# A change to a kernel

A Trainium2 kernel in Tile. Each change is traced through the code before it is run; then its result is given, and at the end why.

## The inputs

From the reference program:

~~~python
D_MODEL = 2048
BATCH = 1
SEQ = 512
DEPTH = 1
CHUNK = 64
N_MIXERS = 2
EPS = 1e-6
SSM_EXPAND = 2
D_INNER = SSM_EXPAND * D_MODEL
SSM_HEADDIM = 64
SSM_HEADS = D_INNER // SSM_HEADDIM
SSM_GROUPS = 8
SSM_HEADS_PER_GROUP = SSM_HEADS // SSM_GROUPS
SSM_STATE = 128
SSM_CONV = 4
SSD_CHUNK = CHUNK
CONV_DIM = D_INNER + 2 * SSM_GROUPS * SSM_STATE
SSM_IN = D_INNER + CONV_DIM + SSM_HEADS
DT_MIN = 1e-3
DT_MAX = 1e-1
POOL_EXPAND = 2
D_POOL = POOL_EXPAND * D_MODEL
POOL_WINDOWS = (2, 4, 8, 16)
POOL_GROUPS = len(POOL_WINDOWS)
POOL_GROUP_DIM = D_POOL // POOL_GROUPS
kernel_name = "hybrid_ssd_multiscale_pool_trunk"
_drawn_inputs = setup_inputs
def setup_inputs(seed: int = 0) -> dict:
    key = jax.random.key(seed)
    ks = jax.random.split(key, 20)
    n_a = (DEPTH + N_MIXERS - 1) // N_MIXERS
    n_b = DEPTH // N_MIXERS
    f32 = jnp.float32
    x = jax.random.normal(ks[0], (BATCH, SEQ, D_MODEL), f32)
    ln_g = 1.0 + 0.05 * jax.random.normal(ks[1], (DEPTH, D_MODEL), f32)
    final_g = 1.0 + 0.05 * jax.random.normal(ks[2], (D_MODEL,), f32)
    ssm_w_in = jax.random.normal(ks[3], (n_a, D_MODEL, SSM_IN), f32) * D_MODEL ** -0.5
    ssm_conv_w = jax.random.normal(ks[4], (n_a, SSM_CONV, CONV_DIM), f32) * SSM_CONV ** -0.5
    ssm_conv_b = 0.01 * jax.random.normal(ks[5], (n_a, CONV_DIM), f32)
    u_dt = jax.random.uniform(ks[6], (n_a, SSM_HEADS), f32)
    dt0 = jnp.exp(u_dt * (np.log(DT_MAX) - np.log(DT_MIN)) + np.log(DT_MIN))
    ssm_dt_bias = dt0 + jnp.log(-jnp.expm1(-dt0))
    ssm_a_log = jnp.log(jax.random.uniform(ks[7], (n_a, SSM_HEADS), f32, 1.0, 16.0))
    ssm_d = 1.0 + 0.1 * jax.random.normal(ks[8], (n_a, SSM_HEADS), f32)
    ssm_norm_g = 1.0 + 0.05 * jax.random.normal(ks[9], (n_a, D_INNER), f32)
    ssm_w_out = jax.random.normal(ks[10], (n_a, D_INNER, D_MODEL), f32) * D_INNER ** -0.5
    pool_w_in = jax.random.normal(ks[11], (n_b, D_MODEL, 2 * D_POOL), f32) * D_MODEL ** -0.5
    pool_w_group = jax.random.normal(ks[12], (n_b, POOL_GROUPS, POOL_GROUP_DIM, POOL_GROUP_DIM), f32) * POOL_GROUP_DIM ** -0.5
    pool_scale = 1.0 + 0.1 * jax.random.normal(ks[13], (n_b, D_POOL), f32)
    pool_w_out = jax.random.normal(ks[14], (n_b, D_POOL, D_MODEL), f32) * D_POOL ** -0.5
    return {"x": x, "ln_g": ln_g, "final_g": final_g,
            "ssm_w_in": ssm_w_in, "ssm_conv_w": ssm_conv_w, "ssm_conv_b": ssm_conv_b,
            "ssm_dt_bias": ssm_dt_bias, "ssm_a_log": ssm_a_log, "ssm_d": ssm_d,
            "ssm_norm_g": ssm_norm_g, "ssm_w_out": ssm_w_out,
            "pool_w_in": pool_w_in, "pool_w_group": pool_w_group,
            "pool_scale": pool_scale, "pool_w_out": pool_w_out}
def setup_inputs(seed=0):
    import zlib
    import numpy as np
    out = dict(_drawn_inputs(seed))
    spreads = {}
    factors = {'ssm_conv_b': 5.767}
    for name, (base, spread) in spreads.items():
        noise = np.random.default_rng([zlib.crc32(name.encode()), seed]).standard_normal(out[name].shape)
        drawn = base * np.exp(spread * noise) if base else spread * noise
        out[name] = __import__('jax').numpy.asarray(drawn.astype(out[name].dtype))
    for name, factor in factors.items():
        out[name] = (out[name] * factor).astype(out[name].dtype)
    return out
~~~

## The kernel

This version passes the check below. Parts that the changes do not touch are left out, as marked.

~~~python
from contextlib import ExitStack
import numpy as np
import concourse.bass as bass
import concourse.tile as tile
from concourse import mybir
from concourse._compat import with_exitstack
from concourse.masks import make_identity
F32 = mybir.dt.float32
F32R = mybir.dt.float32r
AF = mybir.ActivationFunctionType
ALU = mybir.AluOpType
MANUAL = {mybir.EngineType.PE, mybir.EngineType.SP, mybir.EngineType.Pool}
P = 128
L = 512
DM = 2048
KT = DM // P
DI = 4096
G = 8
H = 64
HD = 64
NC = L // P
UPG = 4
NU = G * UPG
EPS = 1e-6
KH = KT // 2
LH = L // 2
@with_exitstack
def mamba_layer(ctx: ExitStack, tc: tile.TileContext, d: dict, out: bass.AP):
    nc = tc.nc
    V, S, T, Q = nc.vector, nc.scalar, nc.tensor, nc.gpsimd
    sl = slice(None)
    ctx.enter_context(tc.manual_schedule(engines=MANUAL))
    urgent = tc.high_priority
    const = ctx.enter_context(tc.tile_pool(name="const", bufs=1))
    wp = ctx.enter_context(tc.tile_pool(name="wp", bufs=3))
    dram = ctx.enter_context(tc.tile_pool(name="dram", bufs=1, space=bass.MemoryType.DRAM))
    def psum(name, bufs):
        return tc.tile_pool(name=name, bufs=bufs, space=bass.MemoryType.PSUM)
    ps_mm = ctx.enter_context(psum("ps_mm", 2))
    ph1 = ExitStack()
    sp = ph1.enter_context(tc.tile_pool(name="ssd", bufs=1))
    phx = ExitStack()
    xp = phx.enter_context(tc.tile_pool(name="xhat", bufs=1, side="right"))
# ... lines 44 to 48 left out
    lng = const.tile([P, KT], F32, name="lng")
    S.dma_start(lng, d["lng"])
    one = const.tile([P, 1], F32, name="one")
    V.memset(one, 1.0)
    S.activation(one, one, AF.Identity)
    par = const.tile([P, 48 * 5 + 2 * NU], F32, name="par")
# ... lines 55 to 58 left out
    dab = const.tile([P, 2 * H], F32, name="dab")
    dtb, expa = dab[:, 0:H], dab[:, H:2 * H]
    RB = {"ra": 3, "rb": 1, "rc": 2}
    def load_piece(src, shape, name="ra"):
        raw = wp.tile(shape, F32, name=name, bufs=RB[name])
        nc.sync.dma_start(raw, src)
        return raw
    def split_piece(raw, shape, pool, names=("hi", "lo"), bufs=None):
        hi = pool.tile(shape, F32R, name=names[0], bufs=bufs)
        lo = pool.tile(shape, F32R, name=names[1], bufs=bufs)
        S.copy(out=hi, in_=raw)
        V.tensor_tensor(out=lo, in0=raw, in1=hi, op=ALU.subtract)
        return hi, lo
    def rsqrt_small(dst, ssq, pool, n, width, tag, bufs=1):
        v = pool.tile([P, width], F32, name=f"{tag}_v", bufs=bufs)
        V.tensor_scalar(out=v, in0=ssq, scalar1=1.0 / n, scalar2=EPS, op0=ALU.mult, op1=ALU.add)
        r = pool.tile([P, width], F32, name=f"{tag}_r", bufs=bufs)
        S.activation(r, v, AF.Sqrt)
        V.reciprocal(r, r)
        t = pool.tile([P, width], F32, name=f"{tag}_t", bufs=bufs)
        V.tensor_tensor(out=t, in0=r, in1=r, op=ALU.mult)
        V.tensor_tensor(out=t, in0=t, in1=v, op=ALU.mult)
        V.tensor_scalar(out=t, in0=t, scalar1=-0.5, scalar2=1.5, op0=ALU.mult, op1=ALU.add)
        V.tensor_tensor(out=dst, in0=r, in1=t, op=ALU.mult)
    yscr = [dram.tile([P, UPG, L], F32, name=f"yscr{g}") for g in range(G)]
    cscr = dram.tile([H, L], F32, name="cscr")
    escr = dram.tile([H, 2 * P], F32, name="escr")
    NPL = 8
# ... lines 87 to 92 left out
    quads = seq[NPL // 2:]
    tile_of = {"z": 0, "x": 32, "B": 64, "C": 72}
    QS = 28
    at = {s: i * KT for i, s in enumerate(plain)}
# ... lines 97 to 99 left out
    END = NPL * KT + len(quads) * QS
    WSH = [P, 8, P]
    OSH = [P, 2, L]
    def every(*pairs):
        return [(s, pairs) for s in range(4)]
# ... lines 105 to 107 left out
    def n_pieces(blk):
        return sum(len(pairs) for _, pairs in blk) if type(blk) is list else 0
    QSH = [P, 4, LH]
    base = [END]
# ... lines 112 to 114 left out
    def wo_src(p, s):
        return d["wo"][p // 2, s, :, p % 2 * 2:p % 2 * 2 + 2, :]
# ... lines 117 to 119 left out
    def w_half(s, half):
        kind, i = s
        return d["wi"][tile_of[kind] + i, :, half * 8:half * 8 + 8, :]
    def get_piece(n):
        if n < 2 * NPL and n not in pieces:
            pieces[n] = split_piece(load_piece(w_half(plain[n // 2], n % 2), WSH, rtag[n % 4]), WSH, wp)
    def get_out(n, name="ra"):
        if n < len(wo_order) and n not in opieces:
            opieces[n] = split_piece(load_piece(wo_src(*wo_order[n]), OSH, name), OSH,
                                     *((op, ("oh", "ol")) if n % 4 == 3 else (wp,)))
    xh = xp.tile([P, KT, L], F32R, name="xh")
    xl = xp.tile([P, KT, L], F32R, name="xl")
    SSH = [P, 4, LH]
    xr = sp.tile([P, L + 3], F32, name="xr")
    def load_x(k2):
        raw = xp.tile([P, 2, L], F32, name=f"s{k2}")
        n = 2 if k2 else 1
        for j in range(0, 2, n):
            nc.sync.dma_start(raw[:, j:j + n, :], d["xT"][:, 2 * k2 + j:2 * k2 + j + n, :])
        return raw
    def split_x(k2, raw):
        for j in range(2):
            k = 2 * k2 + j
            S.activation(xh[:, k, :], raw[:, j, :], AF.Identity, scale=lng[:, k:k + 1])
            V.scalar_tensor_tensor(out=xl[:, k, :], in0=raw[:, j, :], scalar=lng[:, k:k + 1],
                                   in1=xh[:, k, :].bitcast(F32), op0=ALU.mult, op1=ALU.subtract)
    sx = const.tile([P, L], F32, name="sx")
    ssq = const.tile([P, 2 * NC], F32, name="ssq")
    def square_x(i):
        raw = xp.tile([P, DM // 2], F32, name=f"s{8 + i % 4}")
        nc.sync.dma_start(raw, d["x"][i // 2 * P:(i // 2 + 1) * P, (i % 2) * (DM // 2):(i % 2 + 1) * (DM // 2)])
        S.activation(raw, raw, AF.Square, accum_out=ssq[:, i:i + 1])
    def mm_k(ps, w, k8, k):
        hi, lo = w
        T.matmul(ps, hi[:, k8, :], xh[:, k, :], start=k == 0, stop=False)
        T.matmul(ps, hi[:, k8, :], xl[:, k, :], start=False, stop=False)
        T.matmul(ps, lo[:, k8, :], xh[:, k, :], start=False, stop=k == KT - 1)
    ps_bc = [ps_yo.tile([P, L], F32, name="yo"), ps_yd.tile([P, L], F32, name="yd")]
    w0, raws, xraw, dts = {}, {}, {}, {}
    def bc_raw(t, half):
        raws[t, half] = wp.tile(WSH, F32, name=rtag[2 * half + t], bufs=RB[rtag[2 * half + t]])
        names, bufs = (("h1h", "h1l"), 1) if t and half else (("hi", "lo"), None)
        w0[t, half] = [wp.tile(WSH, F32R, name=n, bufs=bufs) for n in names]
    def bc_load(t, half, c):
        nc.sync.dma_start(raws[t, half][:, c, :], w_half(plain[t], half)[:, c, :])
    def bc_split(t, half, c):
        raw, (hi, lo) = raws[t, half], w0[t, half]
        S.copy(out=hi[:, c, :], in_=raw[:, c, :])
        V.tensor_tensor(out=lo[:, c, :], in0=raw[:, c, :], in1=hi[:, c, :], op=ALU.subtract)
    q0, q1 = slice(0, 4), slice(4, 8)
# ... lines 170 to 178 left out
    for k in range(KT):
# ... lines 180 to 206 left out
        if k == 10:
            nc.sync.dma_start(par, d["par"])
            get_piece(4)
            wd = xp.tile([P, KT, HD], F32, name="s0")
# ... lines 211 to 216 left out
    ident = const.tile([P, P], F32, name="ident")
    make_identity(nc, ident)
    mask = const.tile([P, 3, P], F32, name="mask")
# ... lines 220 to 224 left out
    ones = const.tile([P, P], F32, name="ones")
    Q.memset(ones, 1.0)
    Q.memset(xr[:, 0:3], 0.0)
    rtok = const.tile([P, NC], F32, name="rtok")
    rbc = const.tile([P, L], F32, name="rbc")
    def x_norm():
        st4 = const.tile([P, NC], F32, name="st4")
        V.tensor_tensor(out=st4, in0=ssq[:, 0::2], in1=ssq[:, 1::2], op=ALU.add)
        rsqrt_small(rtok, st4, const, DM, NC, "rx")
        diag = sp.tile([P, NC, P], F32, name="z", bufs=2)
        for c in range(NC):
            V.tensor_scalar(out=diag[:, c, :], in0=ident, scalar1=rtok[:, c:c + 1], scalar2=None, op0=ALU.mult)
        def rest():
            prb = ps_tr.tile([P, L], F32, name="tr")
            for c in range(NC):
                T.matmul(prb[:, c * P:(c + 1) * P], ones, diag[:, c, :], start=True, stop=True)
            V.tensor_copy(out=rbc, in_=prb)
        return rest
    dt = const.tile([P, NC, H], F32, name="dt")
    cs = const.tile([P, NC, H], F32, name="cs")
    nwl = const.tile([P, NC, H], F32, name="nwl")
    win = const.tile([P, 2, H], F32, name="win")
    dts["raw"] = wd
    def dt_load():
        wd = dts["raw"]
        wa = [sp.tile([P, KT // 2, P], F32R, name=n) for n in ("csb", "m")]
        for i in range(2):
            c = slice(i * 8, i * 8 + 8)
            S.copy(out=wa[i][:, :, 0:H], in_=wd[:, c, :])
            V.tensor_tensor(out=wa[i][:, :, H:P], in0=wd[:, c, :], in1=wa[i][:, :, 0:H], op=ALU.subtract)
        dts["w"] = wa
    def dt_mm():
        ps = ps_tr.tile([P, L], F32, name="tr")
        for k in range(KT):
            w = dts["w"][k // 8][:, k % 8, :]
            T.matmul(ps, w, xh[:, k, :], start=k == 0, stop=False)
            T.matmul(ps, w, xl[:, k, :], start=False, stop=k == KT - 1)
        dr = sp.tile([P, L], F32, name="sn")
        with urgent():
            V.tensor_tensor(out=dr, in0=ps, in1=rbc, op=ALU.mult)
        dts["r"] = dr
    def dt_softplus():
        pt = ps_tr.tile([P, NC, P], F32, name="tr")
        for c in range(NC):
            T.transpose(pt[:, c, :], dts["r"][:, c * P:(c + 1) * P], ident)
        t0 = sp.tile([P, NC, H], F32, name="z", bufs=2)
        t1 = sp.tile([P, NC, H], F32, name="bt", bufs=2)
        t2 = sp.tile([P, NC, H], F32, name="z", bufs=2)
        with urgent():
            V.tensor_tensor(out=t0, in0=pt[:, :, 0:H], in1=dtb.unsqueeze(1).to_broadcast([P, NC, H]), op=ALU.add)
            V.tensor_tensor(out=t0, in0=pt[:, :, H:P], in1=t0, op=ALU.add)
        V.scalar_tensor_tensor(out=t1, in0=t0, scalar=-1.0, in1=t0, op0=ALU.mult, op1=ALU.max)
        S.activation(t1, t1, AF.Exp, scale=-1.0)
        V.tensor_scalar(out=t2, in0=t1, scalar1=2.0, scalar2=None, op0=ALU.add)
        V.reciprocal(t2, t2)
        V.tensor_tensor(out=t1, in0=t1, in1=t2, op=ALU.mult)
        V.tensor_tensor(out=t2, in0=t1, in1=t1, op=ALU.mult)
        q = sp.tile([P, NC, H], F32, name="bt", bufs=2)
        V.tensor_scalar(out=q, in0=t2, scalar1=1.0 / 17, scalar2=None, op0=ALU.mult)
        for n in (15, 13, 11, 9, 7, 5, 3):
            V.scalar_tensor_tensor(out=q, in0=q, scalar=1.0 / n, in1=t2, op0=ALU.add, op1=ALU.mult)
        V.scalar_tensor_tensor(out=q, in0=q, scalar=1.0, in1=t1, op0=ALU.add, op1=ALU.mult)
        V.tensor_scalar(out=t0, in0=t0, scalar1=0.0, scalar2=None, op0=ALU.max)
        V.scalar_tensor_tensor(out=dt, in0=q, scalar=2.0, in1=t0, op0=ALU.mult, op1=ALU.add)
        S.activation(expa, expa, AF.Exp)
        V.scalar_tensor_tensor(out=t1, in0=dt, scalar=-1.0, in1=expa.unsqueeze(1).to_broadcast([P, NC, H]),
                               op0=ALU.mult, op1=ALU.mult)
        dts["a"] = t1
    def dt_sums():
        pc = ps_tr.tile([P, NC, H], F32, name="tr")
        T.matmul(pc, tri, dts["a"], start=True, stop=True)
        with urgent():
            V.tensor_copy(out=cs, in_=pc)
        pl = ps_tr.tile([P, NC, H], F32, name="tr")
        T.matmul(pl, ones, dts["a"], start=True, stop=True)
        with urgent():
            V.tensor_tensor(out=nwl, in0=pl, in1=cs, op=ALU.subtract)
            V.tensor_tensor(out=win[:, 0, :], in0=nwl[:, 0, :], in1=pl[:, 1, :], op=ALU.add)
        V.tensor_copy(out=win[:, 1, :], in_=nwl[:, 1, :])
        S.activation(win, win, AF.Exp)
    def dt_spread():
        pct = ps_tr.tile([H, NC, P], F32, name="tr")
        for c in range(NC):
            T.transpose(pct[:, c, :], cs[:, c, :], ident)
        cst = sp.tile([H, NC, P], F32, name="sn")
        with urgent():
            V.tensor_copy(out=cst, in_=pct)
        nc.sync.dma_start(cscr, cst.rearrange("h c l -> h (c l)"))
        ec = sp.tile([H, 2, P], F32, name="m")
        S.activation(ec[:, 0, :], cst[:, 2, :], AF.Exp)
        S.activation(ec[:, 1, :], cst[:, 3, :], AF.Exp, bias=cst[:, 2, P - 1:P])
        nc.sync.dma_start(escr, ec.rearrange("h c l -> h (c l)"))
    def conv_silu(t, name):
        ca = sp.tile([P, L], F32, name=name, bufs=2)
        V.tensor_scalar(out=ca, in0=xr[:, 3:L + 3], scalar1=convw[:, t, 3:4], scalar2=convb[:, t:t + 1],
                        op0=ALU.mult, op1=ALU.add)
        for k in range(3):
            V.scalar_tensor_tensor(out=ca, in0=xr[:, k:k + L], scalar=convw[:, t, k:k + 1], in1=ca,
                                   op0=ALU.mult, op1=ALU.add)
        with urgent():
            S.activation(ca, ca, AF.Silu)
        return ca
    def normed(ps):
        V.tensor_tensor(out=xr[:, 3:L + 3], in0=ps, in1=rbc, op=ALU.mult)
    def split(src, shape, name, bufs=1):
        hi = sp.tile(shape, F32R, name=name + "h", bufs=bufs)
        lo = sp.tile(shape, F32R, name=name + "l", bufs=bufs)
        S.copy(out=hi, in_=src)
        V.tensor_tensor(out=lo, in0=src, in1=hi, op=ALU.subtract)
        return hi, lo
    gr = [dict() for _ in range(G)]
    un = [dict() for _ in range(NU)]
    def g_b(g):
        gr[g]["B"] = conv_silu(32 + g, "bc")
    def g_bt(g):
        pbt = ps_tr.tile([P, 2, P], F32, name="tr")
        for c in range(2):
            T.transpose(pbt[:, c, :], gr[g]["B"][:, c * P:(c + 1) * P], ident)
        Bt = sp.tile([P, 2, P], F32, name="bt", bufs=2)
        with urgent():
            S.copy(out=Bt, in_=pbt)
        gr[g]["Bt"] = Bt
    def g_c(g):
        gr[g]["C"] = conv_silu(40 + g, "bc")
        gr[g]["Cs"] = split(gr[g]["C"][:, LH:L], [P, LH], "cst", 2)
    def g_cb(g, i):
        if i == 0:
            gr[g]["cbm"] = sp.tile([P, 2, 3, P], F32, name="cbm")
        B, C = gr[g]["B"], gr[g]["C"]
        pcb = ps_tr.tile([P, 3, P], F32, name="tr")
        s0 = slice(i * 2 * P, i * 2 * P + P)
        s1 = slice(i * 2 * P + P, (i + 1) * 2 * P)
        T.matmul(pcb[:, 0::2, :], B[:, s0], C[:, i * 2 * P:(i + 1) * 2 * P], start=True, stop=True)
        T.matmul(pcb[:, 1, :], B[:, s1], C[:, s1], start=True, stop=True)
        with urgent():
            V.tensor_tensor(out=gr[g]["cbm"][:, i], in0=pcb, in1=mask, op=ALU.mult)
    def u_load(u):
        csb = sp.tile([P, 2, L], F32, name="csb")
        nc.sync.dma_start(csb, cscr[2 * u:2 * u + 2, :].partition_broadcast(P))
        ecs = sp.tile([P, 2 * P], F32, name="ecs", bufs=3)
        for hh in range(2):
            nc.sync.dma_start(ecs[hh * HD:hh * HD + HD, :], escr[2 * u + hh, :].partition_broadcast(HD))
        un[u]["csb"], un[u]["ecs"] = csb, ecs
    def u_decay(u):
        csb, h0, cbm = un[u]["csb"], 2 * u, gr[u // UPG]["cbm"]
        m = sp.tile([P, 2, 6, P], F32, name="m")
# ... lines 371 to 380 left out
        V.tensor_tensor(out=m6, in0=m6, op=ALU.mult,
                        in1=cbm.rearrange("p c b l -> p (c b) l").unsqueeze(2).to_broadcast([P, 6, 2, P]))
        un[u]["m"] = m
    def u_x(u):
        un[u]["xs"] = conv_silu(u, "xs")
    def u_xt(u):
        xs, h0 = un[u]["xs"], 2 * u
        pt = ps_tr.tile([P, NC, 2, HD], F32, name="tr")
        for c in range(NC):
            T.transpose(pt[:, c], xs[:, c * P:(c + 1) * P], ident)
        xd = sp.tile([P, NC, 2, HD], F32, name="xd")
# ... lines 392 to 394 left out
        xw = sp.tile([P, 2, 2, HD], F32, name="xw")
        V.tensor_tensor(out=xw, in0=xd[:, 0:2],
                        in1=win[:, :, h0:h0 + 2].unsqueeze(3).to_broadcast([P, 2, 2, HD]), op=ALU.mult)
        un[u]["xd"], un[u]["xw"] = xd, xw
    def u_state(u):
        pyo = ps_yo.tile([P, 3, P], F32, name="yo")
        Bt, xw = gr[u // UPG]["Bt"], un[u]["xw"]
        for c in range(2):
            T.matmul(pyo[:, 2, :], Bt[:, c, :], xw[:, c].rearrange("p h d -> p (h d)"), start=c == 0, stop=c == 1)
        with urgent():
            un[u]["sts"] = split(pyo[:, 2, :], [P, P], "sts")
        un[u]["pyo"] = pyo
    def u_yd(u):
        pyd = ps_yd.tile([P, 2, 2 * P], F32, name="yd")
        xs, x, m = un[u]["xs"], un[u]["xd"], un[u]["m"]
        for i in range(2):
            for hh in range(2):
                r = slice(hh * HD, hh * HD + HD)
                T.matmul(pyd[r, i, :], x[:, 2 * i, hh, :], m[:, i, hh::4, :],
                         start=i == 0, stop=False, skip_group_check=True)
            for hh in range(2):
                r = slice(hh * HD, hh * HD + HD)
                T.matmul(pyd[r, i, P:2 * P], x[:, 2 * i + 1, hh, :], m[:, i, 2 + hh, :],
                         start=False, stop=i == 1, skip_group_check=True)
        y = xs
        V.scalar_tensor_tensor(out=y, in0=xs, scalar=dskip[:, u:u + 1], in1=pyd.rearrange("p c l -> p (c l)"),
                               op0=ALU.mult, op1=ALU.add)
        un[u]["y"] = y
    def u_yo(u):
        y, ecs, z = un[u]["y"], un[u]["ecs"], un[u]["z"]
        pyo = un[u]["pyo"].rearrange("p b l -> p (b l)")[:, 0:2 * P]
        (ah, al), (bh, bl) = un[u]["sts"], gr[u // UPG]["Cs"]
        T.matmul(pyo, ah, bh, start=True, stop=False)
        T.matmul(pyo, ah, bl, start=False, stop=False)
        T.matmul(pyo, al, bh, start=False, stop=True)
        V.tensor_tensor(out=ecs, in0=pyo, in1=ecs, op=ALU.mult)
        V.tensor_tensor(out=y[:, 2 * P:L], in0=y[:, 2 * P:L], in1=ecs, op=ALU.add)
        V.tensor_tensor(out=y, in0=y, in1=z, op=ALU.mult)
        nc.sync.dma_start(yscr[u // UPG][:, u % UPG, :], y)
        if u == 0:
            S.activation(sx, y, AF.Square)
        else:
            S.activation(z, y, AF.Square)
            V.tensor_tensor(out=sx, in0=sx, in1=z, op=ALU.add)
    lo_, hi_ = slice(0, LH), slice(LH, L)
    form = {}
    def x_forms(g, j):
        k = 4 * g + 2 * j
        n1, n2 = [(sp if n in ("csb", "m") else wp).tile([P, 2, L], F32, name=n, bufs=1)
                  for n in (("csb", "m"), ("h1h", "h1l"))[j]]
        for n, k0 in ((n1, k), (n2, KH + k)):
            nc.sync.dma_start(n, d["xT"][:, k0:k0 + 2, :])
            for i in range(2):
                S.activation(n[:, i, :], n[:, i, :], AF.Identity, scale=lng[:, k0 + i:k0 + i + 1])
        if j == 0:
            for f, s in ((1, 0), (2, 4), (4, 8)):
                form[f, g] = [xp.tile(SSH, F32R, name=f"s{s + 2 * g + i}") for i in range(2)]
        jj = slice(2 * j, 2 * j + 2)
        t = wp.tile([P, 2, 2, LH], F32, name="rc", bufs=2)
        t1, t2 = t[:, 0], t[:, 1]
        def put(f, t):
            hi, lo = [x[:, jj, :] for x in form[f, g]]
            S.copy(out=hi, in_=t)
            V.tensor_tensor(out=lo, in0=t, in1=hi, op=ALU.subtract)
        V.tensor_tensor(out=t1, in0=n2[:, :, hi_], in1=n1[:, :, hi_], op=ALU.subtract)
        V.scalar_tensor_tensor(out=t2, in0=t1, scalar=-1.0, in1=n1[:, :, lo_], op0=ALU.mult, op1=ALU.subtract)
        put(1, t1)
        V.scalar_tensor_tensor(out=t1, in0=t2, scalar=-1.0, in1=n2[:, :, lo_], op0=ALU.mult, op1=ALU.subtract)
        put(2, t2)
        put(4, t1)
    def x_form3(j):
        kk = slice(2 * j, 2 * j + 2)
        h, lo = xh[:, kk, hi_], xl[:, kk, hi_]
        t = xr[:, 3:L + 3].rearrange("p (k l) -> p k l", k=2)
        V.tensor_tensor(out=t, in0=xh[:, kk, lo_], in1=h, op=ALU.subtract)
        V.tensor_tensor(out=t, in0=t, in1=xl[:, kk, lo_], op=ALU.add)
        V.tensor_tensor(out=t, in0=t, in1=lo, op=ALU.subtract)
        S.copy(out=h, in_=t)
        V.tensor_tensor(out=lo, in0=t, in1=h, op=ALU.subtract)
    def q_src(n, half, tile_):
        if n < len(quads):
            return w_half(quads[n][tile_], half), WSH
        i, s = divmod(n - len(quads), 4)
        return d["wq"][oquads[i][half], s, tile_], QSH
    def q_split(n, f, own=False):
        raw = qs[n][f]
        with urgent() if n >= len(quads) else ExitStack():
            qs[n, f] = split_piece(raw, WSH if n < len(quads) else QSH, wp, *((("h1h", "h1l"), 1) if own else ()))
    def q_load(n, f, half, tile_, name):
        qs.setdefault(n, {})[f] = load_piece(*q_src(n, half, tile_), name)
    def q_fetch(n, f, old, half, tile_):
        raw = qs[n][old]
        nc.gpsimd.dma_start(raw, q_src(n, half, tile_)[0], accum_op=ALU.add)
        qs[n][f] = raw
    def q_add(n, f, old, other):
        raw = qs[n][old]
        V.tensor_tensor(out=raw, in0=raw, in1=qs[n][other], op=ALU.add)
        qs[n][f] = raw
    qs = {}
    oquads = [blk for blk in blocks if type(blk) is tuple]
    def q_events(n, b, last, e=0):
        for o, f, a in ((-38 - e, q_load, ("R11", 0, 0, "ra")), (-23 - e, q_split, ("R11", True)),
                        (-23 - e, q_fetch, ("T1", "R11", 0, 1)), (-3 - e // 2, q_split, ("T1",)),
                        (-12 - e // 2, q_load, ("R22", 1, 1, "rc")), (1 - e // 2, q_add, ("T2", "T1", "R22")),
                        (5, q_split, ("R22",)), (9, q_split, ("T2",)),
                        (-8, q_load, ("R21", 1, 0, "rc")), (12, q_add, ("T4", "T2", "R21")),
                        (13, q_split, ("R21",)),
                        (-7, q_load, ("R12", 0, 1, "rb")), (-7, q_fetch, ("T3", "R12", 1, 1)),
                        (17, q_split, ("T3",)), (23 if last else 29, q_split, ("T4",))):
            add(b + o, f, n, *a)
    def operand(f, k):
        if f in (1, 2, 4):
            return [x[:, k % 4, :] for x in form[f, k // 4]]
        k0, tt = {11: (0, lo_), 3: (0, hi_), 12: (KH, lo_), 22: (KH, hi_)}[f]
        return [x[:, k0 + k, tt] for x in (xh, xl)]
    def product(ps, w, f, first, step):
        for k in range(KH):
            if k % 2 == 0:
                run(step + k // 2)
            hi, lo = w()
            ah, al = operand(f, k)
            T.matmul(ps, hi[:, k, :], ah, start=first and k == 0, stop=False, skip_group_check=True)
            T.matmul(ps, hi[:, k, :], al, start=False, stop=False, skip_group_check=True)
            T.matmul(ps, lo[:, k, :], ah, start=False, stop=k == KH - 1, skip_group_check=True)
    def pair(n, prev):
        b = NPL * KT + n * QS
        (kp, ip), (kq, iq) = quads[n]
        s_, r_ = ps_s.tile([P, L], F32, name="S")[:, lo_], ps_q.tile([P, LH], F32, name="R")
        sn = sp.tile([P, 2, LH], F32, name="sn")
        zq = xr[:, 3:L + 3] if kq == "C" else sp.tile([P, L], F32, name="z", bufs=2)
        W = lambda f: lambda: qs[n, f]
        product(s_, W("R11"), 11, True, b)
        A = ps_mm.tile([P, L], F32, name="mm")
        with urgent():
            S.copy(out=A[:, lo_], in_=s_)
        product(r_, W("T1"), 1, True, b + 4)
        with urgent():
            S.copy(out=sn[:, 1, :], in_=r_)
        if prev:
            prev(b + 8)
        else:
            for i in range(8, 12):
                run(b + i)
        product(r_, W("R22"), 4, False, b + 12)
        product(s_, W("T2"), 2, False, b + 16)
        with urgent():
            S.copy(out=sn[:, 0, :], in_=s_)
            V.tensor_tensor(out=zq[:, lo_], in0=r_, in1=sn[:, 0, :], op=ALU.add)
        product(A[:, lo_], W("R21"), 12, False, b + 20)
        product(s_, W("T3"), 3, False, b + 24)
        with urgent():
            V.tensor_tensor(out=zq[:, hi_], in0=s_, in1=sn[:, 1, :], op=ALU.add)
            S.copy(out=A[:, hi_], in_=s_)
        if kq == "C":
            V.scalar_tensor_tensor(out=zq, in0=zq, scalar=-1.0, in1=rbc, op0=ALU.mult, op1=ALU.mult)
            g_c(iq)
        else:
            V.tensor_tensor(out=zq, in0=zq, in1=rbc, op=ALU.mult)
            S.activation(zq, zq, AF.Silu, scale=-1.0)
            un[iq]["z"] = zq
        def last(step):
            product(A[:, hi_], W("T4"), 22, False, step)
            with urgent():
                normed(A)
            (g_b if kp == "B" else u_x)(ip)
            qs.pop(n)
        return last
    ev = {}
    def add(step, f, *a):
        ev.setdefault(step, []).append((f, a))
    for g in range(1, G):
        add(at["B", g] + (30 if ("B", g) in plain else 60), g_bt, g)
        for i in range(2):
            add(at["x", 4 * g] + 30 + 4 * i, g_cb, g, i)
    ramp = [[66, 71, 58, 75, 87, 92], [56, 65, 50, 68, 86, 92]]
    for u in range(NU):
        w = ramp[u] if u < len(ramp) else [28, 42, 56, 62, 65, 70]
        for o, f in zip(w, (u_load, u_decay, u_xt, u_state, u_yd, u_yo)):
            add(at["x", u] + o, f, u)
    for n in range(len(quads)):
        q_events(n, NPL * KT + n * QS, n == len(quads) - 1, 0 if n else 14)
    for i in range(4):
        add(49 + 7 * i, x_forms, i // 2, i % 2)
        add(114 + 4 * i, x_form3, i)
    def run(step):
        for f, a in ev.pop(step, ()):
            f(*a)
    def finish(n, ps):
        kind, i = plain[n]
        if kind == "z":
            z = sp.tile([P, L], F32, name="z", bufs=2)
            V.tensor_tensor(out=z, in0=ps, in1=rbc, op=ALU.mult)
            S.activation(z, z, AF.Silu)
            un[i]["z"] = z
        else:
            normed(ps)
            {"B": g_b, "C": g_c, "x": u_x}[kind](i)
    def split_y(yr, k, h, lo):
        S.activation(h, yr, AF.Identity, scale=ng[:, k:k + 1])
        V.scalar_tensor_tensor(out=lo, in0=yr, scalar=ng[:, k:k + 1], in1=h.bitcast(F32), op0=ALU.mult,
                               op1=ALU.subtract)
    YB = {0: "h1", 1: "ya", 2: "yb", 3: "ya", 12: "yb", 13: "ya", 14: "yb", 15: "yc"}
    def load_y(p):
        n = YB[p]
        pool = wp if n == "h1" else op if n == "ya" else fp
        early = p in (0, 2)
        yr = (wp if early else op).tile([P, 2, L], F32, name="ra" if early else "yr", bufs=RB["ra"] if early else 2)
        nc.sync.dma_start(yr, yscr[p // 2][:, p % 2 * 2:p % 2 * 2 + 2, :])
        h, lo = [pool.tile([P, 2, L], F32R, name=n + c, bufs=1) for c in "hl"]
        for j in range(2):
            split_y(yr[:, j, :], 2 * p + j, h[:, j, :], lo[:, j, :])
        ys[p] = h, lo
    ys = {}
    add(END - QS + 8, load_y, 0)
    add(END - 9, get_out, 0, "rc")
    add(END - 4, get_out, 1, "rb")
    b0 = 2 * KT
    st = {}
    def norm_a():
        with urgent():
            st["rest"] = x_norm()
    def norm_b():
        with urgent():
            st["rest"]()
        finish(0, ps_bc[0])
        finish(1, ps_bc[1])
        finish(2, st["x0"])
    add(b0 + 3, dt_load)
    add(b0 + 10, norm_a)
    add(b0 + 16, norm_b)
    add(b0 + 16, dt_mm)
    add(b0 + 44, g_bt, 0)
    add(b0 + 26, dt_softplus)
    add(b0 + 36, g_cb, 0, 0)
    add(b0 + 39, g_cb, 0, 1)
    add(b0 + 56, dt_sums)
    add(b0 + 62, dt_spread)
    for n in range(2, NPL):
        ps = None
        for k in range(KT):
            if k % 8 == 0:
                get_piece(2 * n + k // 8 + 2)
            run(n * KT + k)
            if ps is None:
                ps = (ps_mm.tile([P, L], F32, name="mm") if n % 2 == 0 else
                      ps_s.tile([P, L], F32, name="S"))
# ... lines 641 to 645 left out
        else:
            finish(n, ps)
    prev = None
    for n in range(len(quads)):
        prev = pair(n, prev)
    step = END
    yform = {}
    yraw = {}
    def y_fetch(i, j):
        yraw[i, j] = n1, n2 = [op.tile([P, 2, L], F32, name="yr", bufs=2) for _ in range(2)]
        for n, g in zip((n1, n2), oquads[i]):
            nc.sync.dma_start(n, yscr[g][:, 2 * j:2 * j + 2, :])
            for k in range(2):
                kk = 4 * g + 2 * j + k
                S.activation(n[:, k, :], n[:, k, :], AF.Identity, scale=ng[:, kk:kk + 1])
    def y_forms(i, j):
        n1, n2 = yraw.pop((i, j))
        if j == 0:
            for f in YF:
                yform[i, f] = [op.tile(QSH, F32R, name=f"f{f}{c}") for c in "hl"]
        jj = slice(2 * j, 2 * j + 2)
        t = fp.tile([P, 2, 2, LH], F32, name="yt")
        t1, t2 = t[:, 0], t[:, 1]
        def put(f, t):
            hi, lo = [x[:, jj, :] for x in yform[i, f]]
            S.copy(out=hi, in_=t)
            V.tensor_tensor(out=lo, in0=t, in1=hi, op=ALU.subtract)
        put(11, n1[:, :, lo_])
        V.tensor_tensor(out=t1, in0=n2[:, :, hi_], in1=n1[:, :, hi_], op=ALU.subtract)
        put(1, t1)
        V.scalar_tensor_tensor(out=t2, in0=t1, scalar=-1.0, in1=n1[:, :, lo_], op0=ALU.mult, op1=ALU.subtract)
        V.tensor_tensor(out=n1[:, :, hi_], in0=n1[:, :, lo_], in1=n1[:, :, hi_], op=ALU.subtract)
        V.scalar_tensor_tensor(out=t1, in0=t2, scalar=-1.0, in1=n2[:, :, lo_], op0=ALU.mult, op1=ALU.subtract)
        put(4, t1)
        put(2, t2)
        put(12, n2[:, :, lo_])
        put(3, n1[:, :, hi_])
        put(22, n2[:, :, hi_])
    YF = (11, 1, 4, 2, 12, 3, 22)
    def oproduct(ps, i, w, f, first, step):
        yh, yl = yform[i, f]
        for t in range(2):
            tt = slice(t * P, (t + 1) * P)
            for k in range(4):
                if k % 2 == 0:
                    run(step + 2 * t + k // 2)
                hi, lo = w()
                st, en = first and t == 0 and k == 0, k == 3
                T.matmul(ps[:, t, :], yh[:, k, tt], hi[:, k, :], start=st, stop=False, skip_group_check=True)
                T.matmul(ps[:, t, :], yl[:, k, tt], hi[:, k, :], start=False, stop=False, skip_group_check=True)
                T.matmul(ps[:, t, :], yh[:, k, tt], lo[:, k, :], start=False, stop=en, skip_group_check=True)
    def opair(i, s, b, prev):
        n = len(quads) + 4 * i + s
        s_, r_ = [ps_o.tile([P, 2, LH], F32, name="mm") for _ in range(2)]
        W = lambda f: lambda: qs[n, f]
        c = [slice(s * L + h * LH, s * L + h * LH + LH) for h in range(2)]
        p0, p1 = acc[:, 0:2, c[0]], acc[:, 2:4, c[0]]
        q0, q1 = acc[:, 0:2, c[1]], acc[:, 2:4, c[1]]
        oproduct(s_, i, W("R11"), 11, True, b)
        A0 = ps_mm.tile([P, 2, LH], F32, name="mm")
        with urgent():
            S.copy(out=A0, in_=s_)
        oproduct(r_, i, W("T1"), 1, True, b + 4)
        with urgent():
            V.tensor_tensor(out=q1, in0=q1, in1=r_, op=ALU.subtract)
        if prev:
            prev(b + 8)
        else:
            for k in range(8, 12):
                run(b + k)
        oproduct(r_, i, W("R22"), 4, False, b + 12)
        V.tensor_tensor(out=q0, in0=q0, in1=r_, op=ALU.subtract)
        oproduct(s_, i, W("T2"), 2, False, b + 16)
        with urgent():
            V.tensor_tensor(out=q0, in0=q0, in1=s_, op=ALU.subtract)
        oproduct(A0, i, W("R21"), 12, False, b + 20)
        V.tensor_tensor(out=p0, in0=p0, in1=A0, op=ALU.add)
        oproduct(s_, i, W("T3"), 3, False, b + 24)
        A1 = ps_mm.tile([P, 2, LH], F32, name="mm")
        with urgent():
            S.copy(out=A1, in_=s_)
        V.tensor_tensor(out=q1, in0=q1, in1=s_, op=ALU.subtract)
        def last(step):
            oproduct(A1, i, W("T4"), 22, False, step)
            V.tensor_tensor(out=p1, in0=p1, in1=A1, op=ALU.add)
            qs.pop(n)
        return last
    def mm_o(ps, w, y, t, first, last):
        tt = slice(t * P, (t + 1) * P)
        for k in range(2):
            hi, lo, yh, yl = w[0][:, k, :], w[1][:, k, :], y[0][:, k, tt], y[1][:, k, tt]
            T.matmul(ps, yh, hi, start=first and k == 0, stop=False)
            T.matmul(ps, yh, lo, start=False, stop=False)
            T.matmul(ps, yl, hi, start=False, stop=last and k == 1)
    def y_norm():
        pssq = ps_tr.tile([P, L], F32, name="tr")
        for c in range(NC):
            T.matmul(pssq[:, c:c + 1], sx[:, c * P:(c + 1) * P], ones[:, 0:1], start=True, stop=True)
        rsqrt_small(ry, pssq[:, 0:NC], const, DI, NC, "ry")
        V.tensor_scalar(out=rms, in0=pssq[:, 0:NC], scalar1=1.0 / DI, scalar2=EPS, op0=ALU.mult, op1=ALU.add)
        V.tensor_tensor(out=rms, in0=rms, in1=ry, op=ALU.mult)
    ry = const.tile([P, NC], F32, name="ry")
    rms = const.tile([P, NC], F32, name="rms")
    add(max(ev) + 8, y_norm)
    wlast = []
    def residual(t, s):
        xt = fp.tile([P, L], F32, name="xt", bufs=2)
        nc.sync.dma_start(xt, d["x"][t * P:(t + 1) * P, s * L:(s + 1) * L])
        a = acc[:, t, s * L:(s + 1) * L]
        V.scalar_tensor_tensor(out=a, in0=xt, scalar=rms[:, t:t + 1], in1=a, op0=ALU.mult, op1=ALU.add)
    def last_piece(i):
        raw = load_piece(wo_src(14 + i % 2, i // 2), OSH)
        hi, lo = [op.tile(OSH, F32R, name=f"f{YF[i]}{c}" if i < 7 else "o" + c) for c in "hl"]
        S.copy(out=hi, in_=raw)
        V.tensor_tensor(out=lo, in0=raw, in1=hi, op=ALU.subtract)
        wlast.append((hi, lo))
    m = 0
    for i, blk in enumerate(blocks):
        if type(blk) is tuple:
            for s in range(4):
                q_events(len(quads) + 4 * m + s, base[i] + s * QS, s == 3)
            for j in range(2):
                add(base[i] - ((50, 32), (54, 32))[m][j], y_fetch, m, j)
                add(base[i] - ((39, 24), (47, 24))[m][j], y_forms, m, j)
            m += 1
    sb = [i for i, blk in enumerate(blocks) if type(blk) is tuple]
    for i in range(16):
        add(base[sb[0]] + 4 + 16 * i, residual, i % 4, i // 4)
    for st, p in ((base[1] + 80, 3), (base[1] + 90, 12), (base[3] + 60, 13),
                  (base[3] + 80, 14), (base[4] + 8, 15)):
        add(st, load_y, p)
    for i in range(7):
        add(base[4] - QS + 5 + 5 * i, last_piece, i)
    for i in sb:
        n0 = sum(n_pieces(b) for b in blocks[:i])
        add(base[i + 1] - 9, get_out, n0, "rc")
        add(base[i + 1] - 4, get_out, n0 + 1, "rb")
    first = [ps_s.tile([P, L], F32, name="S"), ps_mm.tile([P, L], F32, name="mm")]
    for t in range(2):
        for k in range(2):
            run(step)
            step += 1
        mm_o(first[t], opieces[0], ys[0], t, True, True)
    prev(step)
    prev = None
    step += 4
    phx.close()
    op = ctx.enter_context(tc.tile_pool(name="op", bufs=1, side="right"))
    acc = op.tile([P, NC, DM], F32, name="acc")
# ... lines 795 to 798 left out
    for kb, blk in enumerate(blocks[:-1]):
        if type(blk) is tuple:
            assert step == base[kb], (step, base[kb])
            for s in range(4):
                prev = opair(m, s, step, prev)
                step += QS
            m += 1
            continue
        end = n0 + n_pieces(blk) + (n_pieces(blocks[kb + 1]) if kb + 2 < len(blocks) else 0)
        for s, pairs in blk:
            ps = [None] * NC
            for p in pairs:
                for n in range(n0 + 1, min(n0 + 4, end)):
                    get_out(n)
                if kb == 0 and n0 == 0:
                    load_y(1)
                for t in range(NC):
                    if p == pairs[0]:
                        ps[t] = first.pop(0) if first else (ps_o or (ps_s, ps_mm)[t % 2]).tile(
                            [P, L], F32, name="mm" if ps_o or t % 2 else "S")
                    if kb or n0 or t > 1:
                        for k in range(2):
                            run(step)
                            step += 1
                        mm_o(ps[t], opieces[n0], ys[p], t, p == pairs[0], p == pairs[-1])
                    if p == pairs[-1]:
                        a = acc[:, t, s * L:(s + 1) * L]
                        with urgent():
                            if kb == 0 and 0 in pairs:
                                S.copy(out=a, in_=ps[t])
                            else:
                                V.tensor_tensor(out=a, in0=ps[t], in1=a, op=ALU.add)
                    if prev:
                        prev(step)
                        step += 4
                        prev = None
                del opieces[n0]
                n0 += 1
                if n0 == 7:
                    ph1.close()
                    ps_o = ctx.enter_context(psum("ps_o", 6))
                    fp = ctx.enter_context(tc.tile_pool(name="fp", bufs=1))
                    load_y(2)
                    fg = fp.tile([P, DM], F32, name="fg")
                    nc.sync.dma_start(fg, d["fg"].partition_broadcast(P))
    assert not ev, ev
    last_piece(7)
    for t in range(NC):
        ss = fp.tile([P, 4], F32, name="ss", bufs=2)
        for s in range(4):
            ps = ps_o.tile([P, L], F32, name="mm")
# ... lines 850 to 853 left out
            sq = fp.tile([P, L], F32, name="sq", bufs=2)
            S.activation(sq, a, AF.Square, scale=ry[:, t:t + 1], accum_out=ss[:, s:s + 1])
            V.tensor_tensor(out=acc[:, max(t - 1, 0), s * L:(s + 1) * L], in0=a, in1=fg[:, s * L:(s + 1) * L],
                            op=ALU.mult)
        xg = acc[:, max(t - 1, 0), :]
        s1 = fp.tile([P, 1], F32, name="s1", bufs=2)
        V.tensor_reduce(out=s1, in_=ss, axis=mybir.AxisListType.X, op=ALU.add)
        ro = fp.tile([P, 1], F32, name="ro", bufs=2)
        rsqrt_small(ro, s1, fp, DM, 1, "ro", 2)
        V.tensor_tensor(out=ro, in0=ro, in1=ry[:, t:t + 1], op=ALU.mult)
        n = 2 if t < NC - 1 else 4
        for i in range(n):
# ... lines 866 to 868 left out
            else:
                S.activation(xg[:, c], xg[:, c], AF.Identity, scale=ro)
            (nc.sync, nc.scalar)[i // (n - 1)].dma_start(out[t * P:(t + 1) * P, c], xg[:, c])
def layout(x, ln_g, final_g, w_in, conv_w, conv_b, dt_bias, a_log, dsk, norm_g, w_out):
    c = np.ascontiguousarray
    w = w_in[0]
    return {
        "x": c(x[0]),
        "xT": c(x[0].T.reshape(KT, P, L).transpose(1, 0, 2)),
        "lng": c(ln_g[0].reshape(KT, P).T),
        "fg": c(final_g),
        "wi": c(w[:, :10240].reshape(KT, P, 80, P).transpose(2, 1, 0, 3)),
# ... lines 881 to 888 left out
def kernel(x, ln_g, final_g, ssm_w_in, ssm_conv_w, ssm_conv_b, ssm_dt_bias, ssm_a_log, ssm_d,
# ... lines 890 to 895 left out
    d = {n: nc.dram_tensor(f"in_{n}", a.shape, mybir.dt.from_np(a.dtype), kind="ExternalInput").ap()
         for n, a in arrays.items()}
    out = nc.dram_tensor("out", (L, DM), F32, kind="ExternalOutput").ap()
# ... lines 899 to 903 left out
~~~

## The check

Each version is built for the chip and then run in the instruction-level simulator with its race detector on. The run must end, and the outputs must be finite and agree with the reference within bounds. A version can fail by a data race, a semaphore race, a deadlock, NaN or inf, wrong values, a read of memory that it has not written, or a refusal by the build. The simulator fills memory that was never written with NaN and refuses most reads of bytes that still belong to an earlier tile. Tile gives a tile its slot at its first write; tiles of one tag take their slots in the order in which the code first writes them, while other ready work may be reordered; a deadlock over slots is found when the kernel is built.

## Change 1, to the kernel above

~~~diff
--- before.py
+++ after.py
@@ -290,11 +290,12 @@
         V.scalar_tensor_tensor(out=t1, in0=dt, scalar=-1.0, in1=expa.unsqueeze(1).to_broadcast([P, NC, H]),
                                op0=ALU.mult, op1=ALU.mult)
         dts["a"] = t1
-    def dt_sums():
+    def dt_cumul():
         pc = ps_tr.tile([P, NC, H], F32, name="tr")
         T.matmul(pc, tri, dts["a"], start=True, stop=True)
         with urgent():
             V.tensor_copy(out=cs, in_=pc)
+    def dt_sums():
         pl = ps_tr.tile([P, NC, H], F32, name="tr")
         T.matmul(pl, ones, dts["a"], start=True, stop=True)
         with urgent():
@@ -462,13 +463,18 @@
         V.scalar_tensor_tensor(out=t1, in0=t2, scalar=-1.0, in1=n2[:, :, lo_], op0=ALU.mult, op1=ALU.subtract)
         put(2, t2)
         put(4, t1)
+    diff = {}
+    def x_diff(j, name):
+        raw = wp.tile([P, 2, L], F32, name=name, bufs=RB[name])
+        nc.sync.dma_start(raw, d["xT"][:, 2 * j:2 * j + 2, :])
+        for i in range(2):
+            S.activation(raw[:, i, :], raw[:, i, :], AF.Identity, scale=lng[:, 2 * j + i:2 * j + i + 1])
+        V.tensor_tensor(out=raw[:, :, lo_], in0=raw[:, :, lo_], in1=raw[:, :, hi_], op=ALU.subtract)
+        diff[j] = raw[:, :, lo_]
     def x_form3(j):
         kk = slice(2 * j, 2 * j + 2)
         h, lo = xh[:, kk, hi_], xl[:, kk, hi_]
-        t = xr[:, 3:L + 3].rearrange("p (k l) -> p k l", k=2)
-        V.tensor_tensor(out=t, in0=xh[:, kk, lo_], in1=h, op=ALU.subtract)
-        V.tensor_tensor(out=t, in0=t, in1=xl[:, kk, lo_], op=ALU.add)
-        V.tensor_tensor(out=t, in0=t, in1=lo, op=ALU.subtract)
+        t = diff.pop(j)
         S.copy(out=h, in_=t)
         V.tensor_tensor(out=lo, in0=t, in1=h, op=ALU.subtract)
     def q_src(n, half, tile_):
@@ -492,9 +498,9 @@
         qs[n][f] = raw
     qs = {}
     oquads = [blk for blk in blocks if type(blk) is tuple]
-    def q_events(n, b, last, e=0):
+    def q_events(n, b, last, e=0, t1=0):
         for o, f, a in ((-38 - e, q_load, ("R11", 0, 0, "ra")), (-23 - e, q_split, ("R11", True)),
-                        (-23 - e, q_fetch, ("T1", "R11", 0, 1)), (-3 - e // 2, q_split, ("T1",)),
+                        (-23 - e, q_fetch, ("T1", "R11", 0, 1)), (-3 - e // 2 - t1, q_split, ("T1",)),
                         (-12 - e // 2, q_load, ("R22", 1, 1, "rc")), (1 - e // 2, q_add, ("T2", "T1", "R22")),
                         (5, q_split, ("R22",)), (9, q_split, ("T2",)),
                         (-8, q_load, ("R21", 1, 0, "rc")), (12, q_add, ("T4", "T2", "R21")),
@@ -523,16 +529,22 @@
         sn = sp.tile([P, 2, LH], F32, name="sn")
         zq = xr[:, 3:L + 3] if kq == "C" else sp.tile([P, L], F32, name="z", bufs=2)
         W = lambda f: lambda: qs[n, f]
-        product(s_, W("R11"), 11, True, b)
         A = ps_mm.tile([P, L], F32, name="mm")
-        with urgent():
-            S.copy(out=A[:, lo_], in_=s_)
-        product(r_, W("T1"), 1, True, b + 4)
-        with urgent():
-            S.copy(out=sn[:, 1, :], in_=r_)
+        def first(step):
+            product(s_, W("R11"), 11, True, step)
+            with urgent():
+                S.copy(out=A[:, lo_], in_=s_)
+        def second(step):
+            product(r_, W("T1"), 1, True, step)
+            with urgent():
+                S.copy(out=sn[:, 1, :], in_=r_)
         if prev:
+            first(b)
+            second(b + 4)
             prev(b + 8)
         else:
+            second(b)
+            first(b + 4)
             for i in range(8, 12):
                 run(b + i)
         product(r_, W("R22"), 4, False, b + 12)
@@ -565,8 +577,8 @@
     for g in range(1, G):
         add(at["B", g] + (30 if ("B", g) in plain else 60), g_bt, g)
         for i in range(2):
-            add(at["x", 4 * g] + 30 + 4 * i, g_cb, g, i)
-    ramp = [[66, 71, 58, 75, 87, 92], [56, 65, 50, 68, 86, 92]]
+            add(at["x", 4 * g] + 33 + 4 * i, g_cb, g, i)
+    ramp = [[66, 71, 63, 75, 87, 92], [56, 65, 50, 68, 86, 92]]
     for u in range(NU):
         w = ramp[u] if u < len(ramp) else [28, 42, 56, 62, 65, 70]
         for o, f in zip(w, (u_load, u_decay, u_xt, u_state, u_yd, u_yo)):
@@ -575,7 +587,8 @@
         q_events(n, NPL * KT + n * QS, n == len(quads) - 1, 0 if n else 14)
     for i in range(4):
         add(49 + 7 * i, x_forms, i // 2, i % 2)
-        add(114 + 4 * i, x_form3, i)
+        add((106, 110, 108, 112)[i], x_diff, i, ("rb", "rc", "ra", "ra")[i])
+        add(114 + 3 * i, x_form3, i)
     def run(step):
         for f, a in ev.pop(step, ()):
             f(*a)
@@ -622,13 +635,14 @@
     add(b0 + 3, dt_load)
     add(b0 + 10, norm_a)
     add(b0 + 16, norm_b)
-    add(b0 + 16, dt_mm)
+    add(b0 + 18, dt_mm)
     add(b0 + 44, g_bt, 0)
     add(b0 + 26, dt_softplus)
     add(b0 + 36, g_cb, 0, 0)
     add(b0 + 39, g_cb, 0, 1)
-    add(b0 + 56, dt_sums)
-    add(b0 + 62, dt_spread)
+    add(b0 + 59, dt_cumul)
+    add(b0 + 62, dt_sums)
+    add(b0 + 64, dt_spread)
     for n in range(2, NPL):
         ps = None
         for k in range(KT):
@@ -701,16 +715,22 @@
         c = [slice(s * L + h * LH, s * L + h * LH + LH) for h in range(2)]
         p0, p1 = acc[:, 0:2, c[0]], acc[:, 2:4, c[0]]
         q0, q1 = acc[:, 0:2, c[1]], acc[:, 2:4, c[1]]
-        oproduct(s_, i, W("R11"), 11, True, b)
         A0 = ps_mm.tile([P, 2, LH], F32, name="mm")
-        with urgent():
-            S.copy(out=A0, in_=s_)
-        oproduct(r_, i, W("T1"), 1, True, b + 4)
-        with urgent():
-            V.tensor_tensor(out=q1, in0=q1, in1=r_, op=ALU.subtract)
+        def first(step):
+            oproduct(s_, i, W("R11"), 11, True, step)
+            with urgent():
+                S.copy(out=A0, in_=s_)
+        def second(step):
+            oproduct(r_, i, W("T1"), 1, True, step)
+            with urgent():
+                V.tensor_tensor(out=q1, in0=q1, in1=r_, op=ALU.subtract)
         if prev:
+            first(b)
+            second(b + 4)
             prev(b + 8)
         else:
+            second(b)
+            first(b + 4)
             for k in range(8, 12):
                 run(b + k)
         oproduct(r_, i, W("R22"), 4, False, b + 12)
@@ -763,7 +783,7 @@
     for i, blk in enumerate(blocks):
         if type(blk) is tuple:
             for s in range(4):
-                q_events(len(quads) + 4 * m + s, base[i] + s * QS, s == 3)
+                q_events(len(quads) + 4 * m + s, base[i] + s * QS, s == 3, 0, 3 if s == 0 else 0)
             for j in range(2):
                 add(base[i] - ((50, 32), (54, 32))[m][j], y_fetch, m, j)
                 add(base[i] - ((39, 24), (47, 24))[m][j], y_forms, m, j)
@@ -828,7 +848,7 @@
                                 S.copy(out=a, in_=ps[t])
                             else:
                                 V.tensor_tensor(out=a, in0=ps[t], in1=a, op=ALU.add)
-                    if prev:
+                    if prev and t > 0:
                         prev(step)
                         step += 4
                         prev = None
~~~

### Trace

1. The hunks, in order.
- `dt_sums` is cut in two: `dt_cumul` (`pc`, `cs`) and `dt_sums` (`pl`, `nwl`, `win`).
- `x_diff(j, name)` is new: a raw tile in `wp` tag rb/rc/ra, an SP DMA of `xT`, an in-place scale and an in-place subtract. `x_form3` takes `diff.pop(j)` in place of a value built in `xr`.
- `q_events` gets `t1`, moving the T1 split earlier.
- `pair` and `opair`: without `prev`, T1 (into `r_`) comes before R11 (into `s_`).
- `g_cb` goes from +30 to +33, `ramp[0]` u_xt from 58 to 63; `x_diff` at 106, 110, 108, 112; `x_form3` at 114+3i.
- `dt_mm` 48→50, `dt_cumul` 91, `dt_sums` 94, `dt_spread` 96.
- Out-quads with s == 0 split T1 at base-6. `prev` in the out loop runs after t=1.

2. dt chain. `b0` = 32. `cs` is written at 91, read by `nwl` at 94 and by the `dt_spread` transposes at 96. `win` is made at 94. Who reads it first? `u_xt(0)` at at["x",0]+63. With `finish(2, st["x0"])`, x0 is plain index 2, so step 95, after 94; the old 90 would have come too early, and the ramp moved with it. `u_load(0)` at 98 follows the writes of `cscr` and `escr` at 96. For u=1, x1 sits at index 3 or later, so `u_xt(1)` is at 48+50=98 at the earliest, and `u_load(1)` at 104. Ordered.

3. `dts["a"]` is a "bt" tile (bufs=2) and now lives to 94. `q`, the other one, ends at 58; `Bt` of group 0 at 76 takes its slot. The next "bt" is `g_bt(1)`. The list `seq` is left out; if B1 is in the quads it comes after 128. Were it earlier, its copy would merely wait for the `pl` matmul, unless transpose banks ran out. Nothing printed makes that a cycle.

4. `dt_mm` at 50 against `x_forms(0,0)` at 49. `dt_load` puts `wa` into tags "csb" and "m" (one slot each); `x_forms` with j=0 writes new "csb" and "m" tiles by `nc.sync.dma_start(n, ...)`. Formerly the last reader of `wa` was issued at 48; now the SP DMA of 49 stands ahead of it in the code. Does the SP wait close a cycle? The DMA waits for the slot, so for the `dt_mm` matmuls. On PE these stand behind the mm of steps 48 and 49, which use pieces 6 and 7, fetched at steps 32 and 40 (`get_piece(2 * n + k // 8 + 2)`), and behind `norm_b`. They need `wa`, `xh`, `xl` and a "tr" bank, freed by the copy to `rbc`. No SP instruction after 49 feeds any of these. SP halts a little, then goes on. No cycle, provided the manual order holds per engine and not across engines.

5. `x_diff` values. Old: (xh+xl) low half minus (xh+xl) high half, which is lng·x to split precision. New: x scaled by `lng[:, 2j+i]`, low minus high. Same quantity. `raw` is [P,2,L], 4 KiB, as is WSH, so tags do not grow. The DMA writes all of `raw` before the activation reads it; the subtract writes only the low half, element on itself. Operands are SBUF, fp32, legal; `S.copy` to F32R is the same split form.

6. `x_form3` overwrites the high half of `xh`/`xl` for k=2j,2j+1 at 114, 117, 120, 123. Plain tile 7 runs k at step 112+k. For j=1, k=5: k=2,3 are issued. j=2, k=8: 4,5 issued. j=3, k=11: 6,7 issued. The loop's mm lines are left out, but `run` precedes them and the margin is at least one k. Later readers of that half with k<8: only `operand(3, ...)`, which wants the difference.

7. Raw slots around it, run by hand. n=0 has e=14.
- rb (1): `x_diff(0)` at 106, last read 114; R12 load at 121. Clear.
- rc (2): R22 at 109, held to 133; `x_diff(1)` at 110, last read 117; R21 at 120 takes that slot. Clear.
- ra (3): R11 of n=0 at 76, held to T4's split at 157; `x_diff(2)` at 108 to 120; `x_diff(3)` at 112 to 123. The R11 load of n=1 stands at 118: all three are held. The SP DMA waits for `x_form3(2)`. That needs the DMA of 108 (earlier on SP), mm of k=4,5 of tile 7, and ScalarE/VectorE work. Pieces 14 and 15 were fetched at 96 and 104. Nothing after 118 on SP is needed, so it resolves.

8. `pair` with no `prev`: `second(128)` reads T1, split at -3-7 = 118; R11 was split at 91. T2's add into the raw is at 122, after T1's split. `form[1]` exists from steps 49 to 70. Now `first(132)` runs R11 at 132 to 135, and step 133 holds the R11 split of n=1 (156-23), into the one-slot h1h/h1l. Is the tile overwritten while product R11 still has k=2 to 7 ahead? The new tile gets the slot only when the old is released, that is after all its readers. ScalarE's copy waits for those matmuls; they need only `xh`, `xl` and the old h1 tile. The Pool fetch T1 behind it waits likewise; the next Pool fetch, T3 of n=1, is at 149. No cycle, no overwrite.

9. PSUM in `pair`. `s_`, `r_`, `A` come from three pools; each of `s_` and `r_` still begins with a start=True matmul, and the copies to `A[:, lo_]` and `sn[:, 1]` still precede T2 and R22. `A` is named earlier but first written at its copy, so its place in the order of "mm" tiles is unchanged, and with it the written bits it accumulates onto. With `prev` the order is the old one.

10. `opair`: `s_` and `r_` share tag "mm" of `ps_o` (6); the order of first writes swaps, both slots free by then. hi/lo (3): at base-6 only the last out piece (base-8 to base-1) is live, as the block end bounds `get_out`, and that piece (n % 4 == 3) is in oh/ol, not in hi/lo. T1 fits; T2's add at base+1 comes after. The R11 split of s=1 at base+5 lies inside `first`, as in step 8; same argument.

11. `prev` after t=1. T4's product and `A1` live two steps more. `get_out` may want T4's hi/lo slot before `prev` is issued; that copy is for piece n0+2 or later, while t=0 and t=1 read only `opieces[n0]`. PE passes. The event steps still total `step += 4`. The adds into `p1` and `acc` commute.

12. `g_cb` at +33 and +37 precedes `u_decay` at +42; the previous group's last `u_decay`, about 28 steps earlier in start, is issued before. Clear.

13. Weighing. No value, bit or rank of writes changes for the worse. What remains is slot waits that now look forward in the code: SP at 49 on PE at 50, SP at 118 on `x_form3(2)` at 120, and the h1 split inside product R11. The riskiest is the first, closed by `get_piece(2 * n + k // 8 + 2)`, which has PE's inputs in place beforehand. The forecast is a pass; failing that, a slot deadlock found by the build.

Verdict before the run: it passes the check (chance of passing: 80 in 100).

### Result

The version passed the check. It also gave the right result on a Trainium2 chip.

## Why change 1 passed

A near version read memory that it had not written, or went out of bounds:

~~~text
RuntimeError: Attempt to read data for sbuf tensor win_349 (id: 58) accessed memory that's uninitialized
~~~

From that version to this one:

~~~diff
--- before.py
+++ after.py
@@ -579,5 +579,5 @@
         for i in range(2):
             add(at["x", 4 * g] + 33 + 4 * i, g_cb, g, i)
-    ramp = [[66, 71, 58, 75, 87, 92], [56, 65, 50, 68, 86, 92]]
+    ramp = [[66, 71, 63, 75, 87, 92], [56, 65, 50, 68, 86, 92]]
     for u in range(NU):
         w = ramp[u] if u < len(ramp) else [28, 42, 56, 62, 65, 70]
~~~

The easiest break was the move of the `win` writer. `b0` is `2 * KT` = 32, and `finish(2, st["x0"])` makes x0 plain index 2, so at["x", 0] is 32 too. The change issues `dt_sums`, which writes `win`, at 32 + 62 = 94 instead of 32 + 56 = 88. `u_xt(0)` reads `in1=win[:, :, h0:h0 + 2]`. With the old offset 58 it is issued at 90: after 88 in the kernel before the change, but before 94 here. The line that keeps the order is `ramp = [[66, 71, 63, 75, 87, 92], ...`: 32 + 63 = 95.

The near version differs only by 58 in that place, and its message says that tensor `win_349` "accessed memory that's uninitialized". The message does not name the reader. The code gives it: `u_xt(0)` at 90 is the only use of `win` issued ahead of 94, since `u_xt(1)` comes no earlier than 48 + 50 = 98.

The deciding rule comes from code and message together: `run(step)` issues events in step order, so a read issued ahead of every write has no writer to depend on and finds unwritten bytes.

The trace in hindsight. The forecast was right. Step 2 decided it: 95 after 94, and "the old 90 would have come too early", which is what the near version's run shows.

Step 4, "steps 48 and 49, which use pieces 6 and 7": both have k below 8, so they use piece 6 alone; the fetches at 32 and 40 are right. Step 6, "the margin is at least one k": for j=0 at 114 the last matmul issued is k=1, the very index overwritten, so none is to spare.

Step 13 ranks the SP wait at 49 as riskiest; the nearer risk was `win`, one step apart. The pass settles the slot waits of steps 4, 7, 8 and 11: no deadlock. Steps 3, 6 and 12 lean on left-out lines (`seq`, the matmul loop).

To carry over. When a change moves the event that writes a shared tile to a later step, recompute the absolute step of every event that reads it, special first-unit offsets such as `ramp` included, and check that each comes after the write.
